# A change to a kernel

A Trainium2 kernel in raw Bass. Each change is traced through the code before it is run; then its result is given, and at the end why.

## The inputs

From the reference program:

~~~python
D_MODEL = 1024
BATCH = 1
SEQ = 512
DEPTH = 2
PLE_DIM = 256
HEAD_DIM = 64
DA_HEADS = 4
DA_V = 2 * HEAD_DIM
DA_QK = DA_HEADS * 2 * HEAD_DIM
DA_WIDTH = DA_HEADS * DA_V
MLA_HEADS = 8
MLA_NOPE = 64
MLA_ROPE = 32
MLA_V = 64
MLA_Q_RANK = 256
MLA_KV_RANK = 128
MLA_WIDTH = MLA_HEADS * MLA_V
SW_HEADS = 8
SW_KV_HEADS = 2
SW_GROUP = SW_HEADS // SW_KV_HEADS
SW_WINDOW = 128
SW_WIDTH = SW_HEADS * HEAD_DIM
N_BRANCHES = 3
REL_BUCKETS = 32
REL_MAX_DIST = 128
BIAS_HEADS = DA_HEADS + SW_HEADS
Q_BLOCK = 128
ROPE_THETA = 10000.0
EPS = 1e-6
NEG = -1e30
IN_SIZES = (DA_QK, DA_QK, DA_WIDTH, DA_WIDTH,
            MLA_Q_RANK, MLA_KV_RANK, MLA_ROPE, MLA_WIDTH,
            SW_HEADS * HEAD_DIM, SW_KV_HEADS * HEAD_DIM, SW_KV_HEADS * HEAD_DIM, SW_WIDTH,
            N_BRANCHES * D_MODEL)
IN_TOTAL = sum(IN_SIZES)
N_A_LAYERS = DEPTH // 2
N_B_LAYERS = DEPTH - N_A_LAYERS
RMS_EPS = 1e-6
RET_HEADS = D_MODEL // 256
RET_QK_DIM = D_MODEL // RET_HEADS
RET_CHUNK = 128
def setup_inputs(seed=0):
    out = dict(first_inputs(seed))
    for name, value in second_inputs(seed + 1).items():
        if name != "x":
            out[name + "_2"] = value
    return out
def setup_inputs(seed=0):
    import zlib
    import numpy as np
    out = dict(_drawn_inputs(seed))
    spreads = {}
    factors = {'mla_q_norm': 3.226,
     'sw_sinks': 3.552,
     'ret_gn_gain_2': 4.827,
     'kv_norm_2': 5.278,
     'norm_mix_post_2': 4.051,
     'norm_ffn_pre_2': 3.164,
     'norm_ffn_post_2': 4.727,
     'ffn_conv_b_2': 4.657}
    for name, (base, spread) in spreads.items():
        noise = np.random.default_rng([zlib.crc32(name.encode()), seed]).standard_normal(out[name].shape)
        drawn = base * np.exp(spread * noise) if base else spread * noise
        out[name] = __import__('jax').numpy.asarray(drawn.astype(out[name].dtype))
    for name, factor in factors.items():
        out[name] = (out[name] * factor).astype(out[name].dtype)
    return out
~~~

## The kernel

This version passes the check below. Parts that the changes do not touch are left out, as marked.

~~~python
import math
from contextlib import ExitStack, contextmanager
import numpy as np
import concourse.bass as bass
from concourse import mybir
F32 = mybir.dt.float32
F32R = mybir.dt.float32r
I32 = mybir.dt.int32
ALU = mybir.AluOpType
ACT = mybir.ActivationFunctionType
P = 128
SEQ = 512
QT = SEQ // P
D = 1024
KT = D // P
DEPTH = 2
HEAD = 64
# ... lines 18 to 20 left out
FT = DFF // P
FH = FT // 2
# ... lines 23 to 26 left out
LOWEST = -3.0e38
RING = 2
SLOT = 12
LBANKS = 4
S0, TURN, OUTB = 4, 6, 7
# ... lines 32 to 47 left out
STREAM = []
for _l in range(DEPTH):
# ... lines 50 to 56 stand in the diff
    "hi_done", "lo_done", "chunk_done",
    "dve_step", "act_step",
# ... lines 59 to 64 stand in the diff
    "stage_pe", "stage_act", "stage_dve",
    "stage_loads", "stored", "waits_passed",
)
CREDITS = {"chunk_done": RING, "lo_done": RING, "evicted": LBANKS, "scored": 2, "turned": 4,
# ... lines 69 to 82 left out
    def up(self, name, n=1):
        self.k[name] = self.k.get(name, 0) + n
# ... lines 85 to 87 left out
    def one(self, name):
        return self.add(name, 1)
    def at(self, name, plus=0):
        value = self.base.get(name, 0) + self.k.get(name, 0) + plus
        assert not isinstance(value, int) or value > 0, (name, value)
        return value
    def turns(self, n, body):
        before, c0 = dict(self.k), self.c
# ... lines 96 to 157 left out
def two_stacks_kernel(nc, d, out):
    scratch = nc.dram_tensor("bias_vectors", (2, BHEADS, RV), F32, kind="Internal").ap()
    copies = nc.dram_tensor("bias_copies", (BHEADS, P, RV), F32, kind="Internal").ap()
    with ExitStack() as ctx:
        sems = {n: ctx.enter_context(nc.semaphore(n)) for n in SEMAPHORES}
# ... lines 163 to 166 left out
        HH = sb("h_hi", [P, KT, SEQ], F32R)
        HL = sb("h_lo", [P, KT, SEQ], F32R)
# ... lines 169 to 173 left out
        ID = sb("ident", [P, P])
        ONES = sb("ones", [P, P])
        RSTD = sb("rstd", [P, SEQ])
        RSTD2 = sb("rstd2", [P, SEQ])
        VAR = sb("var", [P, SEQ])
        TA = sb("ta", [P, SEQ])
        TB = sb("tb", [P, SEQ])
        TC = sb("tc", [P, SEQ])
# ... lines 182 to 185 left out
        def at(name, shape, offset, dt=F32):
            size = int(np.prod(shape[1:])) * 4
            assert offset + size <= arena_bytes, (name, offset + size, arena_bytes)
            return nc.alloc_sbuf_tensor_at(name, shape, dt, offset=base + offset)
        T1 = SEQ * 4
        ZH = at("zo_hi", [P, 12, SEQ], 0, F32R)
        ZL = at("zo_lo", [P, 12, SEQ], 12 * T1, F32R)
# ... lines 193 to 219 left out
        BDA = at("bias_da", [P, 4, SEQ], o + 22 * T1)
        BSW = at("bias_sw", [P, 4, SEQ], o + 26 * T1)
# ... lines 222 to 243 left out
        M2 = at("m2", [P, KT, SEQ], 2 * FT * T1)
        SQ2 = at("sq2", [P, KT, SEQ], 0)
# ... lines 246 to 260 stand in the diff
              at("dil_mask2", [P, SEQ], 53 * T1)]
        PERM = at("perm_sb", [P, P], 51 * T1 + T1 // 2)
        DF = RSTD2
        MX, NM, DEN, ES, RC1, SINK, ST, NST, LAMC, SUBG = 0, 8, 16, 24, 32, 40, 48, 50, 56, 58
        def sm(c, n=1):
            return SM[:, c:c + n]
# ... lines 267 to 269 left out
        banks = [ctx.enter_context(nc.psum_tensor(f"bank{b}", [P, SEQ], F32)) for b in range(8)]
        block = ctx.enter_context(nc.Block())
        @block.sync
        def _(sp):
# ... lines 274 to 290 left out
                def pair(i):
                    load(w, width, 2 * i)
                    load(w, width, 2 * i + 1)
# ... lines 294 to 338 left out
        def run(e):
# ... lines 340 to 362 left out
            stage("retout", e.linear, 2, RH, RL, M2)
            stage("post_ret", e.postnorm, M2, SQ2, "mixpost0")
            for l in range(DEPTH):
# ... lines 366 to 372 stand in the diff
                stage(f"down{l}", e.linear, 2, FHI, FLO, M2)
                stage(f"postffn{l}", e.postnorm, M2, SQ2, f"ffnpost{l}")
# ... lines 375 to 381 stand in the diff
        @block.tensor
        def _(pe):
            t = Tally(pe)
            class Programs:
                mine, stage = "stage_pe", 0
# ... lines 387 to 398 left out
                    pe.wait_ge(sems["operand"], t.at("operand"))
# ... lines 400 to 405 left out
                def products(self, bank, tile, width, hi, lo, k, start, stop):
                    slot = t.c % RING
                    w = slice(tile * P, (tile + 1) * P)
                    pe.matmul(banks[bank][:], WH[slot][:, w], hi[:, k, :], start=start, stop=False)
                    pe.matmul(banks[bank][:], WH[slot][:, w], lo[:, k, :], start=False, stop=False)
                    return pe.matmul(banks[bank][:], WL[slot][:, w], hi[:, k, :], start=False, stop=stop)
                def begin(self):
                    t.up("lo_done")
                    pe.wait_ge(sems["lo_done"], t.at("lo_done", CREDITS["lo_done"]))
                def finish(self, ins):
                    ins.then_inc(sems["chunk_done"], t.one("chunk_done"))
                    t.c += 1
                def bank_free(self, of=LBANKS):
                    t.up("evicted")
                    pe.wait_ge(sems["evicted"], t.at("evicted", LBANKS - of))
# ... lines 421 to 426 left out
                def sums(self, bank, n, src, name="squared"):
                    for k in range(n):
                        t.up(name)
                        pe.wait_ge(sems[name], t.at(name))
                        ins = pe.matmul(banks[bank][:], ONES[:], src(k), start=(k == 0), stop=(k == n - 1))
                    ins.then_inc(sems["summed"], t.one("summed"))
                def prenorm(self, targets, sq):
# ... lines 434 to 442 stand in the diff
                        self.whole(j % LBANKS)
                    pe.wait_ge(sems["evicted"], t.at("evicted", LBANKS))
# ... lines 445 to 449 left out
                def attention(self, kind, l):
                    def s_unit(i, m):
                        kb, n = key_blocks(kind, i)
# ... lines 453 to 455 left out
                        pe.wait_ge(sems["scored"], t.at("scored"))
# ... lines 457 to 463 left out
                        ins.then_inc(sems["s_ready"], t.one("s_ready"))
                    def t_unit(u, i):
                        _, n = key_blocks(kind, i)
                        t.up("probs")
                        pe.wait_ge(sems["probs"], t.at("probs"))
                        t.up("pt_copied")
                        pe.wait_ge(sems["pt_copied"], t.at("pt_copied"))
                        for b in range(n):
                            ins = pe.transpose(banks[TURN][:, b * P:(b + 1) * P], SS[u % 4][:, b * P:(b + 1) * P], ID[:])
                        ins.then_inc(sems["turned"], t.one("turned"))
                    def pv_unit(n_unit, i, m):
                        kb, n = key_blocks(kind, i)
                        pe.wait_ge(sems["pt_copied"], t.at("pt_copied", CREDITS["pt_copied"]))
# ... lines 477 to 503 left out
                            pe.wait_ge(sems["evicted"], t.at("evicted", LBANKS - (1 if kind == "da" else 3)))
                            self.turn_v(VF)
                            t.up("v_token")
                            pe.wait_ge(sems["v_token"], t.at("v_token"))
                        pe.wait_ge(sems["evicted"], t.at("evicted", LBANKS))
                        t.up("o_used")
                        pe.wait_ge(sems["o_used"], t.at("o_used"))
# ... lines 511 to 528 left out
                def gates(self, l):
                    def body(it):
                        for j in range(6):
# ... lines 532 to 534 left out
                            for k in range(KT):
                                self.products(g, k, 12, HH, HL, k, k == 0, k == KT - 1)
                            for k in range(4):
# ... lines 538 to 544 stand in the diff
                            for c in range(parts):
# ... lines 546 to 551 stand in the diff
                def ple(self, l):
                    t.up("operand", 10)
                    pe.wait_ge(sems["operand"], t.at("operand"))
# ... lines 555 to 565 left out
                    def body(it):
                        for j in range(2):
                            self.whole(2 * j)
                            self.whole(2 * j + 1)
                    t.turns(FT // 2, body)
                def retention(self):
                    def body(h):
# ... lines 573 to 576 left out
                            pe.wait_ge(sems["evicted"], t.at("evicted", LBANKS))
                            if j:
                                pe.wait_ge(sems["v_token"], t.at("v_token"))
# ... lines 580 to 582 left out
                        pe.wait_ge(sems["rotated"], t.at("rotated"))
# ... lines 584 to 586 left out
                                pe.wait_ge(sems["operand"], t.at("operand"))
# ... lines 588 to 591 left out
                            ins.then_inc(sems["s_ready"], t.one("s_ready"))
                        t.up("operand", 2)
                        pe.wait_ge(sems["operand"], t.at("operand"))
                        pe.wait_ge(sems["v_token"], t.at("v_token"))
# ... lines 596 to 607 left out
                            ins = pe.matmul(banks[S0][:], ONES[:], RY[:, e, :], start=(e == 0), stop=(e == 3))
                        ins.then_inc(sems["small"], t.one("small"))
# ... lines 610 to 681 stand in the diff
        @block.scalar
        def _(act):
            t = Tally(act)
            def hi_part():
# ... lines 686 to 701 left out
            class Programs:
# ... lines 703 to 709 left out
                def setup(self):
                    act.sem_inc(sems["pt_copied"], 1)
# ... lines 712 to 721 left out
                    act.wait_ge(sems["operand"], t.at("operand"))
                    act.dma_start(scratch[0], RVF[:]).then_inc(sems["scratch"], t.add("scratch", 16))
                    act.dma_start(scratch[1], RVW[:]).then_inc(sems["scratch"], t.add("scratch", 16))
# ... lines 725 to 728 left out
                    std()
# ... lines 730 to 739 stand in the diff
                    self.v_out(CV[:])
                    t.up("operand")
                    act.wait_ge(sems["operand"], t.at("operand"))
# ... lines 743 to 745 left out
                def attention(self, kind, l):
                    def e_unit(u, m):
                        _, n = key_blocks(kind, UNITS[u][0])
                        t.up("scored")
                        act.wait_ge(sems["scored"], t.at("scored", CREDITS["scored"]))
                        if kind == "sw":
                            act.activation(sm(ES + u), sm(ST + m), ACT.Exp, bias=sm(NM + u)).then_inc(sems["act_step"], t.one("act_step"))
                        act.activation(SS[u % 4][:, 0:n * P], SS[u % 4][:, 0:n * P], ACT.Exp, bias=sm(NM + u), accum_out=sm(DEN + u)).then_inc(sems["exped"], t.one("exped"))
# ... lines 754 to 756 left out
                        act.wait_ge(sems["turned"], t.at("turned", CREDITS["turned"]))
                        t.up("pv_done")
                        act.wait_ge(sems["pv_done"], t.at("pv_done"))
                        act.copy(PT[n_unit % 2][:, 0:n * P], banks[TURN][:, 0:n * P]).then_inc(sems["pt_copied"], t.one("pt_copied"))
# ... lines 761 to 786 left out
                def gates(self, l):
                    def body(it):
                        for j in range(6):
                            hi_part()
                            t.up("gate_in")
                            act.wait_ge(sems["gate_in"], t.at("gate_in"))
# ... lines 793 to 799 stand in the diff
                    t.turns(4, body)
                def ple(self, l):
                    def body(it):
                        for j in range(2):
                            hi_part()
                            t.up("chunk_done")
                            act.wait_ge(sems["chunk_done"], t.at("chunk_done", CREDITS["chunk_done"]))
                            act.activation((TA, TB)[j][:], banks[2 * j][:], ACT.Sigmoid).then_inc(sems["gate"], t.one("gate"))
# ... lines 808 to 811 left out
                    def body(it):
                        for j in range(2):
                            hi_part()
                            hi_part()
                            t.up("gate_in")
                            act.wait_ge(sems["gate_in"], t.at("gate_in"))
                            act.activation(GL[j][:], CO[j][:], ACT.Gelu_apprx_tanh).then_inc(sems["gate"], t.one("gate"))
# ... lines 819 to 844 left out
                def dilated(self):
                    def e_unit(u):
                        t.up("scored")
                        act.wait_ge(sems["scored"], t.at("scored", CREDITS["scored"]))
                        w = dil_width(UNITS[u][0])
                        act.activation(DP[u % 2][:, 0:w], DP[u % 2][:, 0:w], ACT.Exp, bias=sm(NM + u), accum_out=sm(DEN + u)).then_inc(sems["exped"], t.one("exped"))
                    def c_unit(u):
                        i, m = UNITS[u]
                        for g in range(3):
                            _, n = key_blocks("sw" if g == 0 else "da", i)
                            t.up("turned")
                            act.wait_ge(sems["turned"], t.at("turned", CREDITS["turned"]))
                            if g == 0:
# ... lines 858 to 874 stand in the diff
        @block.vector
        def _(dve):
            t = Tally(dve)
            def lo_part():
                if t.c >= len(WIDTH):
                    return
                slot, n = t.c % RING, WIDTH[t.c] * P
                t.up("hi_done")
                dve.wait_ge(sems["hi_done"], t.at("hi_done"))
                dve.tensor_tensor(WL[slot][:, 0:n], RAW[slot][:, 0:n], WH[slot][:, 0:n].bitcast(F32), ALU.subtract).then_inc(sems["lo_done"], t.one("lo_done"))
                t.c += 1
            def passed():
                dve.sem_inc(sems["waits_passed"], 1)
            def signal(name):
                dve.sem_inc(sems[name], 1)
                t.up(name)
            def chunk():
                t.up("chunk_done")
                dve.wait_ge(sems["chunk_done"], t.at("chunk_done", CREDITS["chunk_done"]))
            def split(hi, lo, src):
                dve.tensor_copy(hi, src).then_inc(sems["dve_step"], t.one("dve_step"))
                dve.wait_ge(sems["dve_step"], t.at("dve_step"))
                dve.tensor_tensor(lo, src, hi.bitcast(F32), ALU.subtract).then_inc(sems["dve_step"], t.one("dve_step"))
                dve.wait_ge(sems["dve_step"], t.at("dve_step"))
# ... lines 899 to 904 left out
                dve.reciprocal(dst[:], VAR[:]).then_inc(sems["dve_step"], t.one("dve_step"))
                dve.wait_ge(sems["dve_step"], t.at("dve_step"))
            class Programs:
# ... lines 908 to 917 left out
                    dve.memset(ONES[:], 1.0).then_inc(sems["dve_step"], t.one("dve_step"))
                    dve.wait_ge(sems["dve_step"], t.at("dve_step"))
# ... lines 920 to 922 left out
                    dve.memset(TAB[BUCKETS:BUCKETS + 1, :], 1.0).then_inc(sems["operand"], t.one("operand"))
                    dve.wait_ge(sems["operand"], t.at("operand"))
                    dve.tensor_copy(ANG[:], POSI[:]).then_inc(sems["dve_step"], t.one("dve_step"))
                    dve.wait_ge(sems["dve_step"], t.at("dve_step"))
                    dve.tensor_scalar(ANG[:], ANG[:], COLS[:, 0:1], None, ALU.mult).then_inc(sems["dve_step"], t.one("dve_step"))
                    dve.wait_ge(sems["dve_step"], t.at("dve_step"))
                    dve.tensor_scalar(TC[:], ANG[:], 1.0 / (2 * math.pi), None, ALU.mult).then_inc(sems["dve_step"], t.one("dve_step"))
                    dve.wait_ge(sems["dve_step"], t.at("dve_step"))
                    dve.tensor_scalar(TC[:], TC[:], MAGIC, None, ALU.add).then_inc(sems["dve_step"], t.one("dve_step"))
                    dve.wait_ge(sems["dve_step"], t.at("dve_step"))
                    dve.tensor_scalar(TC[:], TC[:], -MAGIC, None, ALU.add).then_inc(sems["dve_step"], t.one("dve_step"))
                    dve.wait_ge(sems["dve_step"], t.at("dve_step"))
                    for part in (TWO_PI_A, TWO_PI_B, TWO_PI_C):
                        dve.scalar_tensor_tensor(ANG[:], TC[:], -part, ANG[:], ALU.mult, ALU.add).then_inc(sems["dve_step"], t.one("dve_step"))
                        dve.wait_ge(sems["dve_step"], t.at("dve_step"))
                    dve.tensor_scalar(TB[:], ANG[:], math.pi / 2, None, ALU.add).then_inc(sems["dve_step"], t.one("dve_step"))
                    dve.wait_ge(sems["dve_step"], t.at("dve_step"))
                    dve.tensor_scalar(TC[:], TB[:], math.pi, -2 * math.pi, ALU.is_gt, ALU.mult).then_inc(sems["dve_step"], t.one("dve_step"))
# ... lines 941 to 1063 left out
                    def evict(dst, bank, s=None):
                        if s is None:
                            dve.tensor_tensor(dst, banks[bank][:], RSTD[:], ALU.mult).then_inc(sems["evicted"], t.one("evicted"))
                            dve.wait_ge(sems["evicted"], t.at("evicted", CREDITS["evicted"]))
                        else:
                            dve.scalar_tensor_tensor(dst, banks[bank][:], s, RSTD[:], ALU.mult, ALU.mult).then_inc(sems["evicted"], t.one("evicted"))
                            dve.wait_ge(sems["evicted"], t.at("evicted", CREDITS["evicted"]))
# ... lines 1071 to 1156 left out
                def gates(self, l):
                    def body(it):
                        for j in range(6):
                            b, g, T_ = j % 3, 2 * (j % 2), (TA, TB)[j % 2]
# ... lines 1161 to 1165 left out
                            if b == 0:
                                dve.tensor_tensor(TC[:], T_[:], banks[g + 1][:], ALU.mult).then_inc(sems["evicted"], t.one("evicted"))
                                dve.wait_ge(sems["evicted"], t.at("evicted", CREDITS["evicted"]))
                            else:
                                dve.tensor_tensor(T_[:], T_[:], banks[g + 1][:], ALU.mult).then_inc(sems["evicted"], t.one("evicted"))
                                dve.wait_ge(sems["evicted"], t.at("evicted", CREDITS["evicted"]))
                                dve.tensor_tensor(TC[:], TC[:], T_[:], ALU.add).then_inc(sems["dve_step"], t.one("dve_step"))
                                dve.wait_ge(sems["dve_step"], t.at("dve_step"))
                            if b == 2:
# ... lines 1175 to 1181 stand in the diff
                                lo_part()
                                chunk()
                            n = bass.ds(2 * it + j, 1)
                            dve.tensor_copy(m[:, n, :].rearrange("p o n -> p (o n)"), banks[j][:]).then_inc(sems["evicted"], t.one("evicted"))
                    t.turns(4, body)
                def ple(self, l):
                    for k in range(KT):
                        dve.tensor_copy(HH[:, k, :], X[:, k, :]).then_inc(sems["dve_step"], t.one("dve_step"))
# ... lines 1190 to 1241 left out
                def retention(self):
                    t.up("stage_loads", 48)
                    dve.wait_ge(sems["stage_loads"], t.at("stage_loads"))
                    def body(h):
# ... lines 1246 to 1286 left out
                        for e in range(4):
                            T_ = (TA, TB)[e % 2]
# ... lines 1289 to 1293 left out
                            dve.scalar_tensor_tensor(TC[:], RY[:, e, :], gn, RSTD2[:], ALU.mult, ALU.mult).then_inc(sems["dve_step"], t.one("dve_step"))
# ... lines 1295 to 1297 left out
                            dve.tensor_tensor(TC[:], TC[:], T_[:], ALU.mult).then_inc(sems["dve_step"], t.one("dve_step"))
                            dve.wait_ge(sems["dve_step"], t.at("dve_step"))
                            n = bass.ds(4 * h + e, 1)
                            split(RH[:, n, :].rearrange("p o n -> p (o n)"), RL[:, n, :].rearrange("p o n -> p (o n)"), TC[:])
                    t.turns(RET_HEADS, body)
# ... lines 1303 to 1375 stand in the diff
def tiles(w, columns):
    columns = np.asarray(columns)
# ... lines 1378 to 1385 left out
def chunks(parts, width):
    a = np.concatenate(parts, 1)
    return np.ascontiguousarray(a.reshape(P, -1, width * P).transpose(1, 0, 2))
# ... lines 1389 to 1392 left out
def lay_out(a):
# ... lines 1394 to 1423 left out
    parts = []
# ... lines 1425 to 1429 left out
    kv, q = a["att_w_kv_2"], a["att_w_q_2"][0]
    parts = []
# ... lines 1432 to 1438 stand in the diff
        w[f"up{l}"] = chunks(interleave(plain(up, 0, FT), plain(up, DFF, FT)), 8)
        w[f"down{l}"] = chunks(plain(a["ffn_w_down_2"][l]), FH)
# ... lines 1441 to 1444 left out
    for n in GAINS:
# ... lines 1446 to 1448 left out
        else:
            src = {"pre": "norm_pre", "post": "norm_post", "mixpre": "norm_mix_pre_2", "mixpost": "norm_mix_post_2",
# ... lines 1451 to 1475 left out
~~~

## The check

Each version is built for the chip and then run in the instruction-level simulator with its race detector on. The run must end, and the outputs must be finite and agree with the reference within bounds. A version can fail by a data race, a semaphore race, a deadlock, NaN or inf, wrong values, a read of memory that it has not written, or a refusal by the build. The simulator fills memory that was never written with NaN and refuses most reads of bytes that still belong to an earlier tile. The race detector takes semaphore waits and drains, with what follows from them, as order. Queue order serves between TensorE's matmuls and transposes, except in the row-tile case below; on another engine it does not order a compute instruction's write after an earlier compute instruction's read, whatever the distance. It also counts as data races, when nothing orders them, two engines on one PSUM bank and 32-partition quadrant, reads included; two matmuls from different row tiles of one tiling mode into one bank and quadrant; and two Pool instructions in which different Q7 cores both read or both write the same 16 partitions, the cores being counted from each operand's start partition. A wait on an engine's compute instruction covers its earlier compute instructions. Most reads of SBUF or PSUM bytes last written under another tensor's name are refused, padding included.

## Change 1, to the kernel above

~~~diff
--- before.py
+++ after.py
@@ -50,7 +50,7 @@
     STREAM += [(f"lat{_l}", 7, 8), (f"da{_l}", 16, 8), (f"mla{_l}", 8, 8), (f"sw{_l}", 8, 8),
                (f"gate{_l}", 24, 12), (f"wout{_l}", 8, 8), (f"ple{_l}", 8, 10)]
 STREAM += [("ret", 48, 8), ("retout", 16, 8), ("up0", 44, 8), ("down0", 16, FH),
-           ("dil", 48, 12), ("wo", 8, 8), ("up1", 44, 8), ("down1", 16, FH)]
+           ("dil", 72, 8), ("wo", 8, 8), ("up1", 44, 8), ("down1", 16, FH)]
 WIDTH = [w for _, n, w in STREAM for _ in range(n)]
 SEMAPHORES = (
     "loaded", "scratch", "spread", "biased", "raw0", "raw1",
@@ -59,6 +59,7 @@
     "evicted",
     "squared", "summed", "var_ready", "std_ready",
     "operand",
+    "operand_hi",
     "s_ready", "scored", "exped", "probs", "turned", "pt_copied", "pv_done", "o_used",
     "v_turned", "v_token", "z_ready", "gate_in", "gate", "swapped", "rotated", "y_copied", "centred",
     "small",
@@ -246,15 +247,14 @@
         GE = [at(f"conv_in{n}", [P, SEQ + 2], (2 * FT + 2 * n) * T1) for n in range(2)]
         CO = [at(f"conv_out{n}", [P, SEQ], (2 * FT + 4 + n) * T1) for n in range(2)]
         GL = [at(f"gelu{n}", [P, SEQ], (2 * FT + 6 + n) * T1) for n in range(2)]
-        DH = at("dil_hi", [P, KT, SEQ], 0, F32R)
-        DL = at("dil_lo", [P, KT, SEQ], KT * T1, F32R)
-        H2H = at("h2_hi", [P, KT, SEQ], 16 * T1, F32R)
-        H2L = at("h2_lo", [P, KT, SEQ], 24 * T1, F32R)
-        DQ = at("dil_q", [P, 3, SEQ], 32 * T1)
-        DK = at("dil_k", [P, 3, SEQ], 35 * T1)
-        DVT = at("dil_vt", [P, 3, QT, P], 38 * T1)
-        DP = [at(f"dil_p{n}", [P, 10 * P], 41 * T1 + n * 5 * P * 8) for n in range(2)]
-        DPT = [at(f"dil_pt{n}", [P, SEQ], 46 * T1 + n * T1) for n in range(3)]
+        DO = at("dil_out", [P, KT, SEQ], 0)
+        H2H = at("h2_hi", [P, KT, SEQ], 8 * T1, F32R)
+        H2L = at("h2_lo", [P, KT, SEQ], 16 * T1, F32R)
+        DQ = [at(f"dil_q{n}", [P, 3, SEQ], (24 + 9 * n) * T1) for n in range(2)]
+        DK = [at(f"dil_k{n}", [P, 3, SEQ], (27 + 9 * n) * T1) for n in range(2)]
+        DVT = [at(f"dil_vt{n}", [P, 3, QT, P], (30 + 9 * n) * T1) for n in range(2)]
+        DP = [at(f"dil_p{n}", [P, 10 * P], 42 * T1 + n * 5 * P * 8) for n in range(2)]
+        DPT = [at(f"dil_pt{n}", [P, SEQ], 47 * T1 + n * T1) for n in range(2)] + [VAR]
         DC = at("dil_cos", [P, SEQ], 49 * T1)
         DS = at("dil_sin", [P, SEQ], 50 * T1)
         DM = [at("dil_mask0", [P, 2 * P], 51 * T1), at("dil_mask1", [P, SEQ], 52 * T1),
@@ -366,7 +366,7 @@
                 if l == 1:
                     stage("pre_dil", e.prenorm, [(HH, HL, "kv"), (H2H, H2L, "mixpre1")], SQ2)
                     stage("dil", e.dilated)
-                    stage("wo", e.linear, 1, DH, DL, M2)
+                    stage("wo", e.linear, 1, H2H, H2L, M2, DO)
                     stage("post_dil", e.postnorm, M2, SQ2, "mixpost1")
                 stage(f"preffn{l}", e.prenorm, [(HH, HL, f"ffnpre{l}")], SQ2)
                 stage(f"up{l}", e.ffn_up, l)
@@ -375,7 +375,9 @@
         def key_blocks(kind, i):
             n = min(i + 1, 2) if kind == "sw" else i + 1
             return i + 1 - n, n
-        DILS = ((4, 5, 3), (0, 1, 2))
+        DAUX, DSCORES = 2, (3, 4, 5)
+        def dil_bank(par, x):
+            return (par + x) % 2
         def dil_width(i):
             return (key_blocks("sw", i)[1] + 2 * (i + 1)) * P
         UNITS = [(i, m) for i in range(QT) for m in range(2)]
@@ -434,9 +436,9 @@
                     self.sums(OUTB, KT, lambda k: sq[:, k, :])
                 def postnorm(self, m, sq, g):
                     self.sums(OUTB, KT, lambda k: sq[:, k, :])
-                def turn_v(self, src):
+                def turn_v(self, src, bank=TURN):
                     for b in range(QT):
-                        ins = pe.transpose(banks[TURN][:, b * P:(b + 1) * P], src[:, b * P:(b + 1) * P], ID[:])
+                        ins = pe.transpose(banks[bank][:, b * P:(b + 1) * P], src[:, b * P:(b + 1) * P], ID[:])
                     ins.then_inc(sems["v_turned"], t.one("v_turned"))
                 def latents(self, l):
                     for j in range(7):
@@ -538,7 +540,9 @@
                                 ins = self.products(g + 1, KT + k, 12, ZH, ZL, 4 * b + k, k == 0, k == 3)
                             self.finish(ins)
                     t.turns(4, body)
-                def linear(self, parts, hi, lo, m):
+                def linear(self, parts, hi, lo, m, src=None):
+                    if src is not None:
+                        t.up("operand", KT)
                     def body(it):
                         for j in range(2):
                             self.bank_free(2)
@@ -546,6 +550,8 @@
                                 self.begin()
                                 n = WIDTH[t.c]
                                 for k in range(n):
+                                    if src is not None and isinstance(it, int) and it + j == 0:
+                                        pe.wait_ge(sems["operand"], t.at("operand", k + 1 - KT))
                                     ins = self.products(j, k, n, hi, lo, c * n + k, c + k == 0, c == parts - 1 and k == n - 1)
                                 self.finish(ins)
                     t.turns(4, body)
@@ -610,72 +616,93 @@
                         self.sums(S0 + 1, 4, lambda e: RSQ[:, e, :])
                     t.turns(RET_HEADS, body)
                 def dilated(self):
-                    def group(g):
-                        for a in range(3):
-                            hi, lo = (H2H, H2L) if a == 0 else (HH, HL)
-                            self.bank_free(3)
-                            for k in range(KT):
-                                n = a * KT + k
-                                if n % 12 == 0:
-                                    self.begin()
-                                ins = self.products(a, n % 12, 12, hi, lo, k, k == 0, k == KT - 1)
-                                if n % 12 == 11:
-                                    self.finish(ins)
-                        for a in range(2):
+                    def tiles_of(par, x, ks):
+                        hi, lo = (H2H, H2L) if x % 3 == 0 else (HH, HL)
+                        if ks[0] == 0:
+                            self.bank_free(2)
+                            self.begin()
+                        for k in ks:
+                            ins = self.products(dil_bank(par, x), k, 8, hi, lo, k, k == 0, k == KT - 1)
+                        if ks[-1] == KT - 1:
+                            self.finish(ins)
+                    def post(x):
+                        if x % 3 < 2:
                             t.up("operand")
                             pe.wait_ge(sems["operand"], t.at("operand"))
-                            pe.matmul(banks[3][:], PERM[:], (TA if a == 0 else TB)[:], start=True, stop=True).then_inc(sems["swapped"], t.one("swapped"))
+                            if x % 3 == 0:
+                                pe.wait_ge(sems["v_token"], t.at("v_token"))
+                            else:
+                                pe.wait_ge(sems["rotated"], t.at("rotated"))
+                            pe.matmul(banks[DAUX][:], PERM[:], (TA, TB)[x % 3][:], start=True, stop=True).then_inc(sems["swapped"], t.one("swapped"))
                             t.up("rotated")
+                        else:
+                            pe.wait_ge(sems["evicted"], t.at("evicted", LBANKS))
                             pe.wait_ge(sems["rotated"], t.at("rotated"))
-                        pe.wait_ge(sems["evicted"], t.at("evicted", LBANKS))
-                        self.turn_v(DF)
-                        t.up("v_token")
-                        pe.wait_ge(sems["v_token"], t.at("v_token"))
-                    def s_unit(u):
+                            self.turn_v(DF, DAUX)
+                            t.up("v_token")
+                    def s_unit(par, u):
                         i, m = UNITS[u]
                         r = slice(64 * m, 64 * m + 64)
                         t.up("scored")
-                        pe.wait_ge(sems["scored"], t.at("scored"))
+                        pe.wait_ge(sems["scored"], t.at("scored", CREDITS["scored"] - 1))
                         for g in range(3):
                             kb, n = key_blocks("sw" if g == 0 else "da", i)
-                            ins = pe.matmul(banks[DILS[u % 2][g]][:, 0:n * P], DQ[r, g, i * P:(i + 1) * P],
-                                            DK[r, g, kb * P:(kb + n) * P], start=True, stop=True)
+                            ins = pe.matmul(banks[DSCORES[g]][:, 0:n * P], DQ[par][r, g, i * P:(i + 1) * P],
+                                            DK[par][r, g, kb * P:(kb + n) * P], start=True, stop=True)
                         ins.then_inc(sems["s_ready"], t.one("s_ready"))
-                    def t_unit(u):
+                    def t_group(u, g):
                         i, m = UNITS[u]
-                        t.up("probs")
-                        pe.wait_ge(sems["probs"], t.at("probs"))
-                        at_ = 0
-                        for g in range(3):
-                            _, n = key_blocks("sw" if g == 0 else "da", i)
-                            t.up("pt_copied")
-                            pe.wait_ge(sems["pt_copied"], t.at("pt_copied"))
-                            for b in range(n):
-                                ins = pe.transpose(banks[TURN][:, b * P:(b + 1) * P], DP[u % 2][:, at_ + b * P:at_ + (b + 1) * P], ID[:])
-                            ins.then_inc(sems["turned"], t.one("turned"))
-                            at_ += n * P
-                    def pv_unit(u):
+                        at_ = sum(key_blocks("sw" if f == 0 else "da", i)[1] for f in range(g)) * P
+                        t.up("pt_copied")
+                        pe.wait_ge(sems["pt_copied"], t.at("pt_copied"))
+                        for b in range(key_blocks("sw" if g == 0 else "da", i)[1]):
+                            ins = pe.transpose(banks[TURN][:, b * P:(b + 1) * P], DP[u % 2][:, at_ + b * P:at_ + (b + 1) * P], ID[:])
+                        ins.then_inc(sems["turned"], t.one("turned"))
+                    def pv_unit(par, u):
                         i, m = UNITS[u]
                         pe.wait_ge(sems["pt_copied"], t.at("pt_copied", CREDITS["pt_copied"]))
+                        if u == 0:
+                            t.up("o_used")
+                            pe.wait_ge(sems["o_used"], t.at("o_used"))
                         r = slice(64 * m, 64 * m + 64)
                         for g in range(3):
                             kb, n = key_blocks("sw" if g == 0 else "da", i)
                             for b in range(n):
-                                ins = pe.matmul(banks[OUTB][r, i * P:(i + 1) * P], DVT[:, g, kb + b, 64 * m:64 * m + 64],
+                                ins = pe.matmul(banks[OUTB][r, i * P:(i + 1) * P], DVT[par][:, g, kb + b, 64 * m:64 * m + 64],
                                                 DPT[g][:, b * P:(b + 1) * P], start=(g + b == 0), stop=(g == 2 and b == n - 1))
                         ins.then_inc(sems["pv_done"], t.one("pv_done"))
-                    def body(it):
-                        for g in range(3):
-                            group(g)
-                        t.up("o_used")
-                        pe.wait_ge(sems["o_used"], t.at("o_used"))
-                        s_unit(0)
+                    def pair(par, more):
+                        nxt = 1 - par
                         for u in range(len(UNITS)):
                             if u + 1 < len(UNITS):
-                                s_unit(u + 1)
-                            t_unit(u)
-                            pv_unit(u)
-                    t.turns(8, body)
+                                s_unit(par, u + 1)
+                            if u == 0:
+                                if more:
+                                    tiles_of(nxt, 0, range(KT))
+                                post(8)
+                            if more:
+                                tiles_of(nxt, u + 1, range(0, 3))
+                                post(u)
+                            t.up("probs")
+                            pe.wait_ge(sems["probs"], t.at("probs"))
+                            for g, ks in enumerate((range(3, 5), range(5, 7), range(7, 8))):
+                                t_group(u, g)
+                                if more:
+                                    tiles_of(nxt, u + 1, ks)
+                            pv_unit(par, u)
+                        if more:
+                            pe.wait_ge(sems["rotated"], t.at("rotated"))
+                            s_unit(nxt, 0)
+                    for x in range(9):
+                        tiles_of(0, x, range(KT))
+                        if x < 8:
+                            post(x)
+                    pe.wait_ge(sems["rotated"], t.at("rotated"))
+                    s_unit(0, 0)
+                    def body(it):
+                        pair(0, True)
+                        pair(1, not isinstance(it, int) or it < KT // 2 - 1)
+                    t.turns(KT // 2, body)
             e = Programs()
             e.t = t
             run(e)
@@ -730,10 +757,10 @@
                 def postnorm(self, m, sq, g):
                     squares(KT, lambda k: m[:, k, :], lambda k: sq[:, k, :])
                     std()
-                def v_out(self, dst):
+                def v_out(self, dst, bank=TURN):
                     t.up("v_turned")
                     act.wait_ge(sems["v_turned"], t.at("v_turned"))
-                    act.copy(dst, banks[TURN][:].rearrange("p (b k) -> p b k", b=QT)).then_inc(sems["v_token"], t.one("v_token"))
+                    act.copy(dst, banks[bank][:].rearrange("p (b k) -> p b k", b=QT)).then_inc(sems["v_token"], t.one("v_token"))
                 def latents(self, l):
                     for j in range(7):
                         hi_part()
@@ -793,7 +820,10 @@
                             T_ = (TA, TB)[j % 2]
                             act.activation(T_[:], T_[:], ACT.Sigmoid).then_inc(sems["gate"], t.one("gate"))
                     t.turns(4, body)
-                def linear(self, parts, hi, lo, m):
+                def linear(self, parts, hi, lo, m, src=None):
+                    if src is not None:
+                        for k in range(KT):
+                            act.copy(hi[:, k, :], src[:, k, :]).then_inc(sems["operand_hi"], t.one("operand_hi"))
                     def body(it):
                         for j in range(2 * parts):
                             hi_part()
@@ -858,17 +888,31 @@
                                 act.wait_ge(sems["pv_done"], t.at("pv_done", CREDITS["pv_done"]))
                             act.copy(DPT[g][:, 0:n * P], banks[TURN][:, 0:n * P]).then_inc(sems["pt_copied"], t.one("pt_copied"))
                         t.up("pv_done")
-                    def body(it):
-                        for g in range(3):
-                            hi_part()
-                            hi_part()
-                            self.v_out(DVT[:, g])
-                        e_unit(0)
+                    def pair(par, more):
+                        nxt = 1 - par
                         for u in range(len(UNITS)):
+                            if more:
+                                hi_part()
                             if u + 1 < len(UNITS):
                                 e_unit(u + 1)
+                            if u == 0:
+                                self.v_out(DVT[par][:, 2], DAUX)
+                                if more:
+                                    hi_part()
+                            elif more and u % 3 == 2:
+                                self.v_out(DVT[nxt][:, u // 3], DAUX)
                             c_unit(u)
-                    t.turns(8, body)
+                        if more:
+                            e_unit(0)
+                    for x in range(9):
+                        hi_part()
+                        if x % 3 == 2 and x < 8:
+                            self.v_out(DVT[0][:, x // 3], DAUX)
+                    e_unit(0)
+                    def body(it):
+                        pair(0, True)
+                        pair(1, not isinstance(it, int) or it < KT // 2 - 1)
+                    t.turns(KT // 2, body)
             e = Programs()
             e.t = t
             run(e)
@@ -1175,7 +1219,12 @@
                                 n = bass.ds(2 * it + j // 3, 1)
                                 split(YH[:, n, :].rearrange("p o n -> p (o n)"), YL[:, n, :].rearrange("p o n -> p (o n)"), TC[:])
                     t.turns(4, body)
-                def linear(self, parts, hi, lo, m):
+                def linear(self, parts, hi, lo, m, src=None):
+                    if src is not None:
+                        for k in range(KT):
+                            t.up("operand_hi")
+                            dve.wait_ge(sems["operand_hi"], t.at("operand_hi"))
+                            dve.tensor_tensor(lo[:, k, :], src[:, k, :], hi[:, k, :].bitcast(F32), ALU.subtract).then_inc(sems["operand"], t.one("operand"))
                     def body(it):
                         for j in range(2):
                             for c in range(parts):
@@ -1303,73 +1352,88 @@
                 def dilated(self):
                     t.up("stage_loads", 96)
                     dve.wait_ge(sems["stage_loads"], t.at("stage_loads"))
-                    def body(it):
+                    def evict(par, x):
+                        chunk()
+                        g, bank = x // 3, banks[dil_bank(par, x)]
+                        if x % 3 == 0:
+                            dve.scalar_tensor_tensor(TA[:], bank[:], float(HEAD ** -0.5), RSTD[:], ALU.mult, ALU.mult).then_inc(sems["evicted"], t.one("evicted"))
+                        else:
+                            dve.tensor_tensor((TB if x % 3 == 1 else DF)[:], bank[:], RSTD[:], ALU.mult).then_inc(sems["evicted"], t.one("evicted"))
+                        dve.wait_ge(sems["evicted"], t.at("evicted", CREDITS["evicted"]))
+                        if x % 3 < 2:
+                            signal("operand")
+                            dst, T_ = ((DQ, TA), (DK, TB))[x % 3]
+                            dve.tensor_tensor(dst[par][:, g, :], T_[:], DC[:], ALU.mult).then_inc(sems["dve_step"], t.one("dve_step"))
+                    def rotate(par, x):
+                        dst = ((DQ, DK)[x % 3])[par][:, x // 3, :]
+                        t.up("swapped")
+                        dve.wait_ge(sems["swapped"], t.at("swapped"))
+                        dve.tensor_tensor(TC[:], banks[DAUX][:], DS[:], ALU.mult).then_inc(sems["dve_step"], t.one("dve_step"))
+                        dve.wait_ge(sems["dve_step"], t.at("dve_step"))
+                        dve.tensor_tensor(dst, dst, TC[:], ALU.add).then_inc(sems["rotated"], t.one("rotated"))
+                    def u1(u):
+                        i, m = UNITS[u]
+                        t.up("s_ready")
+                        dve.wait_ge(sems["s_ready"], t.at("s_ready"))
+                        if u >= 2:
+                            t.up("turned", 3)
+                            dve.wait_ge(sems["turned"], t.at("turned", CREDITS["turned"]))
+                        at_ = 0
                         for g in range(3):
-                            lo_part()
-                            chunk()
-                            dve.scalar_tensor_tensor(TA[:], banks[0][:], float(HEAD ** -0.5), RSTD[:], ALU.mult, ALU.mult).then_inc(sems["evicted"], t.one("evicted"))
-                            dve.wait_ge(sems["evicted"], t.at("evicted", CREDITS["evicted"]))
-                            lo_part()
-                            chunk()
-                            dve.tensor_tensor(TB[:], banks[1][:], RSTD[:], ALU.mult).then_inc(sems["evicted"], t.one("evicted"))
-                            dve.wait_ge(sems["evicted"], t.at("evicted", CREDITS["evicted"]))
-                            dve.tensor_tensor(DF[:], banks[2][:], RSTD[:], ALU.mult).then_inc(sems["evicted"], t.one("evicted"))
-                            dve.wait_ge(sems["evicted"], t.at("evicted", CREDITS["evicted"]))
-                            for a, dst in enumerate((DQ, DK)):
-                                T_ = (TA, TB)[a]
-                                signal("operand")
-                                dve.tensor_tensor(dst[:, g, :], T_[:], DC[:], ALU.mult).then_inc(sems["dve_step"], t.one("dve_step"))
-                                dve.wait_ge(sems["dve_step"], t.at("dve_step"))
-                                t.up("swapped")
-                                dve.wait_ge(sems["swapped"], t.at("swapped"))
-                                dve.tensor_tensor(TC[:], banks[3][:], DS[:], ALU.mult).then_inc(sems["dve_step"], t.one("dve_step"))
-                                dve.wait_ge(sems["dve_step"], t.at("dve_step"))
-                                dve.tensor_tensor(dst[:, g, :], dst[:, g, :], TC[:], ALU.add).then_inc(sems["rotated"], t.one("rotated"))
-                                dve.wait_ge(sems["rotated"], t.at("rotated"))
-                        def u1(u):
-                            i, m = UNITS[u]
-                            t.up("s_ready")
-                            dve.wait_ge(sems["s_ready"], t.at("s_ready"))
-                            if u >= 2:
-                                t.up("turned", 3)
-                                dve.wait_ge(sems["turned"], t.at("turned", CREDITS["turned"]))
-                            at_ = 0
-                            for g in range(3):
-                                w = key_blocks("sw" if g == 0 else "da", i)[1] * P
-                                full = 2 * P if g == 0 else SEQ
-                                passed()
-                                dve.tensor_tensor_reduce(DP[u % 2][:, at_:at_ + w], banks[DILS[u % 2][g]][:, 0:w],
-                                        DM[g][:, full - w:full], 1.0, LOWEST, ALU.add, ALU.max, sm((MX, RC1, ES)[g] + u)).then_inc(sems["dve_step"], t.one("dve_step"))
-                                dve.wait_ge(sems["dve_step"], t.at("dve_step"))
-                                at_ += w
-                            dve.tensor_tensor(sm(MX + u), sm(MX + u), sm(RC1 + u), ALU.max).then_inc(sems["dve_step"], t.one("dve_step"))
-                            dve.wait_ge(sems["dve_step"], t.at("dve_step"))
-                            dve.tensor_tensor(sm(MX + u), sm(MX + u), sm(ES + u), ALU.max).then_inc(sems["dve_step"], t.one("dve_step"))
-                            dve.wait_ge(sems["dve_step"], t.at("dve_step"))
-                            dve.tensor_scalar(sm(NM + u), sm(MX + u), -1.0, None, ALU.mult).then_inc(sems["scored"], t.one("scored"))
-                        def u2(u):
-                            w = dil_width(UNITS[u][0])
-                            t.up("exped")
-                            dve.wait_ge(sems["exped"], t.at("exped"))
-                            dve.reciprocal(sm(RC1 + u), sm(DEN + u)).then_inc(sems["dve_step"], t.one("dve_step"))
-                            dve.wait_ge(sems["dve_step"], t.at("dve_step"))
-                            dve.tensor_scalar(DP[u % 2][:, 0:w], DP[u % 2][:, 0:w], sm(RC1 + u), None, ALU.mult).then_inc(sems["probs"], t.one("probs"))
-                        u1(0)
+                            w = key_blocks("sw" if g == 0 else "da", i)[1] * P
+                            full = 2 * P if g == 0 else SEQ
+                            passed()
+                            dve.tensor_tensor_reduce(DP[u % 2][:, at_:at_ + w], banks[DSCORES[g]][:, 0:w],
+                                    DM[g][:, full - w:full], 1.0, LOWEST, ALU.add, ALU.max, sm((MX, RC1, ES)[g] + u)).then_inc(sems["dve_step"], t.one("dve_step"))
+                            dve.wait_ge(sems["dve_step"], t.at("dve_step"))
+                            at_ += w
+                        dve.tensor_tensor(sm(MX + u), sm(MX + u), sm(RC1 + u), ALU.max).then_inc(sems["dve_step"], t.one("dve_step"))
+                        dve.wait_ge(sems["dve_step"], t.at("dve_step"))
+                        dve.tensor_tensor(sm(MX + u), sm(MX + u), sm(ES + u), ALU.max).then_inc(sems["dve_step"], t.one("dve_step"))
+                        dve.wait_ge(sems["dve_step"], t.at("dve_step"))
+                        dve.tensor_scalar(sm(NM + u), sm(MX + u), -1.0, None, ALU.mult).then_inc(sems["scored"], t.one("scored"))
+                    def u2(u):
+                        w = dil_width(UNITS[u][0])
+                        t.up("exped")
+                        dve.wait_ge(sems["exped"], t.at("exped"))
+                        dve.reciprocal(sm(RC1 + u), sm(DEN + u)).then_inc(sems["dve_step"], t.one("dve_step"))
+                        dve.wait_ge(sems["dve_step"], t.at("dve_step"))
+                        dve.tensor_scalar(DP[u % 2][:, 0:w], DP[u % 2][:, 0:w], sm(RC1 + u), None, ALU.mult).then_inc(sems["probs"], t.one("probs"))
+                    def pair(par, more, it):
+                        nxt = 1 - par
                         for u in range(len(UNITS)):
                             if u + 1 < len(UNITS):
                                 u1(u + 1)
-                            u2(u)
+                            if more:
+                                lo_part()
+                                if u == 0:
+                                    evict(nxt, 0)
+                                    lo_part()
+                                if u % 3 < 2:
+                                    rotate(nxt, u)
+                            if u + 1 < len(UNITS):
+                                u2(u + 1)
+                            if more:
+                                evict(nxt, u + 1)
                         t.up("turned", 6)
                         t.up("pv_done", len(UNITS))
                         dve.wait_ge(sems["pv_done"], t.at("pv_done", CREDITS["pv_done"]))
-                        z = bass.ds(it, 1)
-                        zh = DH[:, z, :].rearrange("p o n -> p (o n)")
-                        zl = DL[:, z, :].rearrange("p o n -> p (o n)")
-                        dve.tensor_copy(zh, banks[OUTB][:]).then_inc(sems["dve_step"], t.one("dve_step"))
-                        dve.wait_ge(sems["dve_step"], t.at("dve_step"))
-                        dve.tensor_tensor(zl, banks[OUTB][:], zh.bitcast(F32), ALU.subtract).then_inc(sems["o_used"], t.one("o_used"))
-                        dve.wait_ge(sems["o_used"], t.at("o_used", CREDITS["o_used"]))
-                    t.turns(8, body)
+                        z = bass.ds(2 * it + par, 1)
+                        dve.tensor_scalar(DO[:, z, :].rearrange("p o n -> p (o n)"), banks[OUTB][:], 1.0, None, ALU.mult).then_inc(sems["o_used"], t.one("o_used"))
+                        if more:
+                            u1(0)
+                            u2(0)
+                    for x in range(9):
+                        lo_part()
+                        evict(0, x)
+                        if x % 3 < 2:
+                            rotate(0, x)
+                    u1(0)
+                    u2(0)
+                    def body(it):
+                        pair(0, True, it)
+                        pair(1, not isinstance(it, int) or it < KT // 2 - 1, it)
+                    t.turns(KT // 2, body)
             e = Programs()
             e.t = t
             run(e)
@@ -1432,7 +1496,7 @@
     for n in range(KT):
         for g in range(3):
             parts += plain(q, D * g + P * n, 1) + plain(kv, D * g + P * n, 1) + plain(kv, 3 * D + D * g + P * n, 1)
-    w["dil"] = chunks(parts, 12)
+    w["dil"] = chunks(parts, 8)
     w["wo"] = chunks(plain(a["att_w_o_2"][0]), 8)
     for l in range(DEPTH):
         up = a["ffn_w_up_2"][l]
~~~

### Trace

1. Hunks in order.
 - STREAM: `("dil", 48, 12)` becomes 72 chunks of 8 tiles. Semaphore `operand_hi` is added.
 - Arena: `DH`/`DL` go, `DO` is at 0..8 T1. `H2H`/`H2L` move to 8 and 16 T1. `DQ`, `DK`, `DVT` are doubled, `DP` moves to 42 T1, `DPT[2]` is `VAR`.
 - Stage `wo` takes `H2H, H2L, M2, DO`.
 - `DILS` becomes `DAUX` (bank 2), `DSCORES` (banks 3, 4, 5) and `dil_bank` (banks 0 and 1).
 - PE: `turn_v` takes a bank, `linear` waits on `operand` per k, `dilated` is pipelined over nine projection tiles.
 - ACT: `v_out` takes a bank, `linear` writes `hi`, `dilated` is re-cut.
 - DVE: `linear` forms `lo`; `dilated` is split into `evict`, `rotate`, `u1`, `u2`, `pair`.
 - Host: `chunks(parts, 8)`.

2. Stream and layout. Old tiles: 48·12 = 576; new: 72·8 = 576, which is 8 outputs × 3 groups × 3 operands × 8 k-tiles. Each projection is now one chunk, as `products(..., k, 8, ...)` reads it. Arena, T1 = 2048 bytes: `DQ[1]` 33–36, `DK[1]` 36–39, `DVT[1]` 39–42 T1. `DP` takes 2·5120 bytes from 42 T1, ending at 47 T1. Two `DPT` end at 49 T1, where `DC` starts. No overlap among them, and nothing passes the old top. The host order q, k, v matches x%3 = 0, 1, 2.

3. Is the tile-bank rotation sound across `par`? `(par + x) % 2` gives x=0..8 banks 0,1,...,0 for par 0; the next set starts on bank 1 with par 1 and ends on bank 1; par 0 then starts on bank 0. Consecutive tiles always alternate, so a two-bank credit fits.

4. Meaning of the `evicted` count. `at` returns `base + k + plus`. DVE increments with `t.one("evicted")` and waits for its own at `CREDITS["evicted"]`, which is LBANKS = 4, so in `dilated`, relative to the stage's start, the semaphore equals 4 plus the number of evictions. On PE, `bank_free` does `t.up("evicted")` first, then waits at `LBANKS - of`. With of=2, the n-th begun tile waits for n + 2, that is n − 2 evictions. A wait at `LBANKS` asks for n + 4: every tile begun so far must be evicted. The old `group` used it after finishing all three tiles.

5. Prologue by hand. `tiles_of(0, x, range(KT))` begins and finishes tile x, then `post(x)`. For x=2, the wait at LBANKS needs evictions of tiles 0, 1, 2. DVE does `lo_part()`, `evict(0, x)`, whose `chunk()` is met by each finish. So `post(2)` passes, as does `post(5)`. Tile 8 is finished and its `post` is left to `pair`.

6. TC and TA reuse on DVE. `rotate` leaves its last add unwaited, and the next `rotate` overwrites TC. Between them stands an `evict`, with `dve.wait_ge(sems["evicted"], ...)` on a later DVE instruction; that wait covers the earlier add. The product into `dst[par]` in `evict` is covered by the `dve_step` wait inside `rotate`. TA and TB are rewritten three tiles later, after `swapped` was met. DF is rewritten after a later tile's `chunk_done`, which follows the transposes in PE order. All closed.

7. `pair(0, True)`, u=0 on PE. `s_unit(par, 1)`; then `tiles_of(nxt, 0, range(KT))` begins and finishes tile 0 of the next set. `post(8)` waits for all begun tiles, which now include next tile 0. DVE at u=0 runs `u1(1)`, `lo_part()`, `evict(nxt, 0)`, then another `lo_part()`; `chunk()` is met because tile 0 was finished. So this instance is only a longer wait. PE then begins tile 1 (k=0..2) and runs `post(0)`: `operand` comes from `evict(nxt, 0)` and `v_token` from ACT's `self.v_out(DVT[par][:, 2], DAUX)`. It proceeds; DVE's `rotate(nxt, 0)` gets `swapped`. Tile 1 finishes in the last `tiles_of` of the g loop, and DVE's `evict(nxt, 1)` follows.

8. u=1. PE begins tile 2, runs `post(1)`, which asks for `operand` and `rotated`, both supplied by `evict(nxt, 1)` and `rotate(nxt, 0)`. Tile 2 finishes after the transposes; DVE ends u=1 with `evict(nxt, 2)`. Evicted of this set: 0, 1, 2.

9. u=2. PE order is:
`tiles_of(nxt, u + 1, range(0, 3))`
`post(u)`
The first begins tile 3: `ks[0] == 0`, so `bank_free(2)` raises the count, and only k = 0, 1, 2 are issued. `ks[-1] == KT - 1` is false, so no `finish`. Then `post(2)`, x % 3 == 2, takes the else branch: `pe.wait_ge(sems["evicted"], t.at("evicted", LBANKS))`. Question: does the count there stop at tile 2? No: tile 3 has been counted. With 9 prologue tiles and 4 tiles of this set, the wait, relative to the stage's start, is 13 + 4, while DVE has done 12 evictions, giving 12 + 4.

10. Can DVE supply the thirteenth? At u=2 it runs `u1(3)`, `lo_part()`, no `rotate`, `u2(3)`, then `evict(nxt, 3)`. That starts with `chunk()`, a wait for tile 3's `chunk_done`. Tile 3's increment is in `self.finish(ins)`, reached only with ks = `range(7, 8)`, after `post(2)` on the same in-order PE stream. PE waits for DVE's eviction; DVE waits for PE's finish. No other instruction in the `dilated` code shown increments `evicted`; the credit surplus is already in the 4. ACT does not break it: after `e_unit(3)` it stops at `v_out(DVT[nxt][:, 0], DAUX)`, for `v_turned`, which PE sends only in `post(2)`.

11. Does a slack of one exist through an off-by-one in the tally? Step 5's use and the old code both have n begun tiles against LBANKS meaning n evictions, so the bias is zero. The wait in `post(0)` and `post(1)` does not use `evicted`, which is why u=0 and u=1 survive.

12. Remaining places. `VAR` as `DPT[2]` is its own name, written by ACT before PE reads it. Scores are single-buffered; `s_unit` waits `scored` at credit − 1, meaning all earlier ones. `linear` with `src`: ACT writes `hi`, DVE subtracts after `operand_hi`, PE waits k+1 counts on the first tile. TURN, OUTB and DAUX remain separate banks 6, 7, 2. `DO` is written through `tensor_scalar` from PSUM to SBUF, as VectorE may do. The bodies of `turns`, `hi_part` and the setup are left out; nothing in step 10 depends on them.

13. Weighing. The cycle in steps 9–10 is met on every schedule, in the first trip of the `dilated` loop at u=2, before `wo` is reached. No certain build refusal or earlier race was found. The forecast is a hang, with PE on `evicted`, DVE on `chunk_done` and ACT on `v_turned`.

Verdict before the run: it deadlocks (chance of passing: 3 in 100).

### Result

The version deadlocked.

~~~text
DeadlockException: Deadlock detected!
simulate(): machine quiescent with 7 timeline(s) still parked — deadlock:
  Core 0: DVE waits for PE, PE waits for DVE.
  The program has branches, so an instruction said to be still to come may never run.
  Core 0: DVE is stuck at I-22309 (TensorScalarPtr, kernel.py:1359): chunk_done (Sem108) is 296 and must be >= 297. PE I-9550 (Matmult, kernel.py:413) would add 1, but comes 26 instructions after I-9521, where PE is stuck; 71 more instructions would add to it.
  Core 0: PE is stuck at I-9521 (EventSemaphore, just before kernel.py:441): evicted (Sem111) is 346 and must be >= 347. DVE I-22309 (TensorScalarPtr, kernel.py:1359) would add 1, but DVE is stuck at it; 65 more instructions would add to it.
  Core 0: SP is stuck at I-24562 (FusedRegOps, just before kernel.py:287): lo_done (Sem107) is 298 and must be >= 299. DVE I-22330 (TensorTensor, kernel.py:928) would add 1, but comes 15 instructions after I-22309, where DVE is stuck; 69 more instructions would add to it.
  Core 0: PL is stuck at I-24511 (EventSemaphore, just after kernel.py:309): barrier_Pool_Activation_PE_DVE_SP_gather (Sem96) is 0 and must be >= 4. SP I-24508 (Drain, just after kernel.py:299) would add 1, but comes 53 instructions after I-24562, where SP is stuck; 3 more instructions would add to it.
  Core 0: ACT is stuck at I-15757 (TensorCopy, kernel.py:763): v_turned (Sem126) is 37 and must be >= 38. PE I-9525 (Matmult, kernel.py:441) would add 1, but comes 4 instructions after I-9521, where PE is stuck; 14 more instructions would add to it.
~~~

## Trying a fix

Steps 9 and 10 found this fault. PE at I-9521 is the wait in `post(2)`, `evicted` 346 against 347; DVE at I-22309 is `chunk()` of `evict(nxt, 3)`, `chunk_done` 296 against 297. ACT's `v_turned` 37 against 38 is step 10's `v_out`. `post(5)` repeats the slip.

~~~diff
--- before.py
+++ after.py
@@ -626,5 +626,5 @@
                         if ks[-1] == KT - 1:
                             self.finish(ins)
-                    def post(x):
+                    def post(x, ahead=0):
                         if x % 3 < 2:
                             t.up("operand")
@@ -637,5 +637,5 @@
                             t.up("rotated")
                         else:
-                            pe.wait_ge(sems["evicted"], t.at("evicted", LBANKS))
+                            pe.wait_ge(sems["evicted"], t.at("evicted", LBANKS - ahead))
                             pe.wait_ge(sems["rotated"], t.at("rotated"))
                             self.turn_v(DF, DAUX)
@@ -683,5 +683,5 @@
                             if more:
                                 tiles_of(nxt, u + 1, range(0, 3))
-                                post(u)
+                                post(u, 1)
                             t.up("probs")
                             pe.wait_ge(sems["probs"], t.at("probs"))
~~~

With one tile begun ahead, `LBANKS - 1` asks for evictions through tile u, which is what fills `DF`; tile u + 1 can then finish. `post(8)` and the prologue keep `LBANKS`, since no unfinished tile is counted there. The next eviction follows PE's wait through `chunk_done`, so no race appears. The remaining risk is a fault that the hang hid, chiefly at the change of stage into `wo`, where ACT reads `DO` with order resting on left-out lines. Chance of passing: 77 in 100.

The patched version passed the check.

The run confirms that PE's wait was the fault and that no second one lay behind it in the check, `wo` included; the patched version was not run on a chip. The patch cures the fault and keeps the pipelining. `post(8)` still waits, with `more`, for next tile 0 too, harmless since that tile is finished. The forecast's risk at `wo` rested on left-out lines and did not appear in the check.

## Why change 1 failed

The rule that decides the case comes from the code: an in-order stream cannot wait for what its own later instruction enables. `LBANKS` means every tile begun, which suited the old `group`, where all three tiles were finished before the wait. The wait has to name DF's producer, tile u, and not the tile still open. A chip would hang as well: the Trainium skill's hang-debugging page names an unsatisfiable set of semaphore waits as a cause, and its tensor-engine page keeps matmuls in program order.

The trace in hindsight. Steps 9 and 10 decided it, and both hold. Step 11 says the waits in `post(0)` and `post(1)` do "not use `evicted`", which holds. Step 7's reading of `post(8)` as "only a longer wait" also holds, since next tile 0 is already finished there. The deadlocked run did not reach `linear` with `DO`, of which step 12 speaks; the patched version ran it and passed. The bodies of `turns` and `hi_part` are left out.

To carry over. When a matmul group is split so that other work runs between its begin and its finish, recheck each wait in between whose count was raised at the begin: it may now ask for the eviction of the group still open.
